# A change to a kernel

A Trainium2 kernel in Tile. Each change is traced through the code before it is run; then its result is given, and at the end why.

## The inputs

From the reference program:

~~~python
D_MODEL = 2048
BATCH = 1
SEQ = 256
DEPTH = 1
D_MIX = D_MODEL
CONV_W = D_MIX // 2
CONV_GROUPS = 16
GLA_HEADS = 4
GLA_DV = D_MIX - CONV_W
HEAD_V = GLA_DV // GLA_HEADS
GLA_DK = GLA_DV // 2
HEAD_K = GLA_DK // GLA_HEADS
GATE_RANK = 16
GATE_TAU = 16
CHUNK = 64
CONV_K = 3
D_FF = 5632
EPS = 1e-6
D_IN = 3 * CONV_W + 2 * GLA_DK + 2 * GLA_DV + GATE_RANK
kernel_name = "hybrid_conv_gla_convffn_adaln"
_drawn_inputs = setup_inputs
def setup_inputs(seed: int = 0) -> dict:
    key = jax.random.key(seed)
    ks = jax.random.split(key, 20)
    n = jax.random.normal
    f = jnp.float32
    L = DEPTH
    return {
        "x": n(ks[0], (BATCH, SEQ, D_MODEL), f),
        "c": n(ks[1], (BATCH, D_MODEL), f),
        "w_mod": n(ks[2], (L, D_MODEL, 6 * D_MODEL), f) * (0.5 * D_MODEL ** -0.5),
        "b_mod": 0.01 * n(ks[3], (L, 6 * D_MODEL), f),
        "mix_pre_w": 1.0 + 0.05 * n(ks[4], (L, D_MODEL), f),
        "mix_post_w": 1.0 + 0.05 * n(ks[5], (L, D_MODEL), f),
        "w_in": n(ks[6], (L, D_MODEL, D_IN), f) * D_MODEL ** -0.5,
        "conv_w": n(ks[7], (L, CONV_K, CONV_W), f) * CONV_K ** -0.5,
        "gate_w2": n(ks[8], (L, GATE_RANK, GLA_DK), f) * GATE_RANK ** -0.5,
        "gate_b": 0.01 * n(ks[9], (L, GLA_DK), f),
        "gla_norm_w": 1.0 + 0.05 * n(ks[10], (L, HEAD_V), f),
        "w_out": n(ks[11], (L, D_MIX, D_MODEL), f) * D_MIX ** -0.5,
        "ffn_pre_w": 1.0 + 0.05 * n(ks[12], (L, D_MODEL), f),
        "ffn_post_w": 1.0 + 0.05 * n(ks[13], (L, D_MODEL), f),
        "w_up": n(ks[14], (L, D_MODEL, 2 * D_FF), f) * D_MODEL ** -0.5,
        "ffn_conv_w": n(ks[15], (L, CONV_K, 2 * D_FF), f) * CONV_K ** -0.5,
        "w_down": n(ks[16], (L, D_FF, D_MODEL), f) * D_FF ** -0.5,
    }
def setup_inputs(seed=0):
    import zlib
    import numpy as np
    out = dict(_drawn_inputs(seed))
    spreads = {}
    factors = {'b_mod': 3.431,
     'mix_post_w': 3.486,
     'gate_b': 8.0,
     'gla_norm_w': 7.809,
     'ffn_pre_w': 2.985,
     'ffn_post_w': 3.92}
    for name, (base, spread) in spreads.items():
        noise = np.random.default_rng([zlib.crc32(name.encode()), seed]).standard_normal(out[name].shape)
        drawn = base * np.exp(spread * noise) if base else spread * noise
        out[name] = __import__('jax').numpy.asarray(drawn.astype(out[name].dtype))
    for name, factor in factors.items():
        out[name] = (out[name] * factor).astype(out[name].dtype)
    return out
~~~

## The kernel

This version passes the check below. Parts that the changes do not touch are left out, as marked.

~~~python
from contextlib import ExitStack
import concourse.bass as bass
from concourse import mybir
from concourse._compat import with_exitstack
F32 = mybir.dt.float32
F32R = mybir.dt.float32r
BF16 = mybir.dt.bfloat16
U8 = mybir.dt.uint8
AF = mybir.ActivationFunctionType
ALU = mybir.AluOpType
AX = mybir.AxisListType
P = 128
D = 2048
T = 256
KT = D // P
DFF = 5632
EPS = 1e-6
NMIX = 48
HEADS = 4
TAU = 16.0
QS = 128.0 ** -0.5
CHUNKS = (2, 4, 5, 5)
PLAIN = ()
NMASK = 6
XRE = 5
NA = 10
G0 = 3
SQ = 1
LEAD = 2
S0 = 61
R0 = 1
ORD = (5, 0, 11, 16, 1, 12, 6, 17, 2, 13, 7, 18, 3, 14, 8, 19, 4, 15, 9, 20, 10, 21)
NBIG = 20
XLD = (4, 8)
NLD = (9, 13)
GATE = (18, 19, 20, 21)
SILU = (17, 18)
CONV = (9, 12, 13, 15)
MODS = (10, 22, 32, 48, 68)
CHUNK1 = 12
BUSY_TAIL = (15, 16, 17)
F2_AT = (68, 73, 16)
FULL = (5, 9, 13)
FULL1 = ()
FULL2 = ()
NRAW = 6
NHI = 3
NLO = 3
NHF = 3
BUSY = (9, 1, 3)
WSLOT = 4
GATE1 = 4
class Unit:
    def __init__(self, prep, low, mm, fin=()):
        self.prep, self.low, self.mm, self.fin = prep, low, mm, fin
        self.early, self.pre, self.mid, self.late = [], [], [], []
        self.hold = 0
def spread(steps, units):
    places = [p for u in units for p in (u.early, u.mid)]
    for i, f in enumerate(steps):
        places[i * len(places) // len(steps)].append(f)
def drive(units):
    due = {}
    n = len(units)
    for i, u in enumerate(units):
        for f in u.early:
            f()
        if u.hold in (0, 5) and i + 2 < n:
            units[i + 2].prep()
        if u.hold in (0, 3) and i + 1 < n:
            units[i + 1].low()
        for f in u.pre:
            f()
        u.mm()
        for f in u.mid:
            f()
        if u.hold in (1, 2):
            units[i + 2].prep()
        for f in due.pop(i, ()):
            f()
        for f in u.late:
            f()
        for lag, f in enumerate(u.fin):
            due.setdefault(i + 1 + lag, []).append(f)
    for i in sorted(due):
        for f in due[i]:
            f()
@with_exitstack
def layer_kernel(ctx: ExitStack, tc, x, c, w_mod, b_mod, mix_pre_w, mix_post_w, w_in, conv_w, gate_w2, gate_b,
# ... lines 90 to 93 left out
    const = ctx.enter_context(tc.tile_pool(name="const", bufs=1))
    small = ctx.enter_context(tc.tile_pool(name="small", bufs=1))
    big = ctx.enter_context(tc.tile_pool(name="big", bufs=NBIG))
    wts = ctx.enter_context(tc.tile_pool(name="wts", bufs=2))
    dram = ctx.enter_context(tc.tile_pool(name="dram", bufs=1, space=bass.MemoryType.DRAM))
    psp = ctx.enter_context(tc.tile_pool(name="psp", bufs=8, space=bass.MemoryType.PSUM))
    uid = [0]
    def nm(s):
        uid[0] += 1
        return f"{s}_{uid[0]}"
    def slot(shape, dt=F32):
        return big.tile(shape, dt, tag="big", name=nm("big"))
    def bank(shape):
        return psp.tile(shape, F32, tag="ps", name=nm("ps"))
    def col(n, name, dt=F32):
        return const.tile([P, n], dt, tag=name, name=name)
    def raw_tile(shape):
        return wts.tile(shape, F32, tag="raw", name=nm("raw"), bufs=NRAW)
    def stt(o, a, s, b, op0=ALU.mult, op1=ALU.add):
        nc.vector.scalar_tensor_tensor(o, a, s, b, op0=op0, op1=op1)
    def high(raw, shape):
        hi = wts.tile(shape, F32R, tag="wh", name=nm("wh"), bufs=NHI)
        nc.scalar.copy(hi, raw)
        return hi
    def low(raw, hi, shape):
        lo = wts.tile(shape, F32R, tag="wl", name=nm("wl"), bufs=NLO)
        nc.vector.tensor_sub(lo, raw, hi.bitcast(F32))
        return lo
# ... lines 122 to 131 left out
    def mod_steps(s0, n, a, w, nj, lag=0):
        accs, cur, rows = [], {}, []
        def use(j, r):
            stt(cur["acc"], r, c_act[:, j:j + 1], cur["acc"])
        def step(j):
# ... lines 137 to 139 left out
            if j == 0:
                acc = cur["acc"] = (slot([P, n, w]) if n * w <= 1024 else
                                    wts.tile([P, n, w], F32, tag="macc", name=nm("macc"), bufs=2))
                accs.extend(acc[:, s, :] for s in range(n))
                nc.gpsimd.memset(acc, 0.0)
                nc.gpsimd.dma_start(acc[0:1, :, :], b_mod_v[:, s0:s0 + n, a:a + w])
            m = nj if j < KT - nj or nj < 4 else 2
            if j % m == 0:
# ... lines 148 to 156 left out
        return accs, [lambda j=j: step(j) for j in range(KT + lag)]
    W0 = CHUNKS[0] * P
    first_acc = slot([P, 2, W0])
    first_b = slot([1, 2, W0])
    first_rows = {}
    def first_load(j, m, tile):
        r = tile([P, m, 2, W0])
        for s in range(2):
            nc.sync.dma_start(r[:, :, s, :], w_mod_v[:, j:j + m, s, 0:W0])
        for i in range(m):
            first_rows[j + i] = r[:, i, :, :]
    def first_step(j):
        cj = c_act[:, j:j + 1]
        if j == 0:
            nc.vector.tensor_scalar_mul(first_acc, first_rows[j], cj)
        else:
            stt(first_acc, first_rows[j], cj, first_acc)
        if j == 3:
            nc.vector.tensor_add(first_acc[0:1], first_acc[0:1], first_b)
    ident = col(P, "ident")
    nc.gpsimd.dma_start(ident, ident_in)
    nc.gpsimd.dma_start(first_b, b_mod_v[:, 0:2, 0:W0])
    ones = col(P, "ones")
    nc.gpsimd.memset(ones, 1.0)
    ones_r = col(P, "ones_r", F32R)
    nc.vector.tensor_copy(ones_r, ones)
    busy_r = slot([P, 4, P], F32R)
    nc.vector.tensor_copy(busy_r, ones.unsqueeze(1).to_broadcast([P, 4, P]))
    def keep_busy(n):
        ps = bank([P, 4, P])
        for i in range(n):
            nc.tensor.matmul(ps, ones_r, busy_r, start=i == 0, stop=i == n - 1)
    xs = [[None, None], [None, None]]
    NSV = 58
    sv_r = const.tile([NSV, P], F32, tag="sv_r", name="sv_r")
    sv = col(NSV, "sv")
    def small_columns():
        ps = bank([P, NSV])
        nc.tensor.transpose(ps, sv_r, ident[:NSV, :NSV])
        nc.vector.tensor_copy(sv, ps)
    pre_c, fpre_c = sv[:, 0:16], sv[:, 16:32]
    def conv_c(k, o):
        return sv[:, 32 + k * 8 + o:33 + k * 8 + o]
    fcw = const.tile([P, 3, 88], F32, tag="fcw", name="fcw")
    def load_fcw():
        fr = slot([88, 3, P])
        nc.gpsimd.dma_start(fr, ffn_conv_w.rearrange("l k (o p) -> (l o) k p", p=P))
        ps = bank([P, 3, 88])
        for k in range(3):
            nc.tensor.transpose(ps[:, k, :], fr[:, k, :], ident[:88, :88])
        nc.scalar.copy(fcw, ps)
    gla = {}
    alr_w = const.tile([P, KT, 16], F32, tag="alr_w", name="alr_w")
    def load_small():
        nc.gpsimd.dma_start(sv_r[0:16, :], mix_pre_w.rearrange("l (o p) -> (l o) p", p=P))
        nc.gpsimd.dma_start(sv_r[16:32, :], ffn_pre_w.rearrange("l (o p) -> (l o) p", p=P))
        nc.gpsimd.dma_start(sv_r[32:56, :], conv_w.rearrange("l k (o p) -> (l k o) p", p=P))
        nc.gpsimd.dma_start(sv_r[56:58, :], gla_norm_w.rearrange("l (o p) -> (l o) p", p=P))
    def load_gate():
        gw = gla["w"] = slot([17, 512])
        nc.gpsimd.dma_start(gw[0:16, :], gate_w2[0])
        nc.gpsimd.dma_start(gw[16:17, :], gate_b)
    def load_x(t):
        for h in range(2):
            xs[t][h] = slot([P, 1024])
            nc.sync.dma_start(xs[t][h], x[t * P:(t + 1) * P, h * 1024:(h + 1) * 1024])
    masks = const.tile([P, NMASK, P], U8, tag="masks", name="masks")
    def load_masks():
        masks_f = slot([P, NMASK, P])
        nc.gpsimd.dma_start(masks_f, masks_in)
        nc.gpsimd.tensor_copy(masks, masks_f)
    reset = col(T, "reset")
    nc.gpsimd.memset(reset, 1.0)
    for i in range(4):
        nc.gpsimd.memset(reset[:, i * 64:i * 64 + 1], 0.0)
    def split_acc(accs):
        n = len(accs)
        hi = wts.tile([P, n, 2048 // n], F32R, tag="wh", name=nm("wh"), bufs=NHI)
        lo = wts.tile([P, n, 2048 // n], F32R, tag="wl", name=nm("wl"), bufs=NLO)
        for s in range(n):
            nc.scalar.copy(hi[:, s, :], accs[s])
        for s in range(n):
            nc.vector.tensor_sub(lo[:, s, :], accs[s], hi[:, s, :].bitcast(F32))
            accs.append((hi[:, s, :], lo[:, s, :]))
    def mod_columns(accs, n, pre, tagname):
        ash = const.tile([P, 2 * n], F32, tag=tagname, name=nm("ash"))
        st = {}
        def products(tiles=None):
            r = ones if len(accs) == 2 else ones_r
            if "ps" not in st:
                st["ps"] = bank([P, 4 * n + P])
            for o in (range(2 * n) if tiles is None else tiles):
                cs = slice((o % n) * P, (o % n + 1) * P)
                terms = (accs[o // n],) if len(accs) == 2 else accs[2 + o // n]
                for j, t in enumerate(terms):
                    nc.tensor.matmul(st["ps"][:, 2 * o:2 * o + P], t[:, cs], r, start=j == 0, stop=j == len(terms) - 1)
        def columns():
            nc.vector.tensor_copy(ash[:, :n], st["ps"][:, 0:2 * n:2])
            stt(ash[:, n:], st["ps"][:, 2 * n:4 * n:2], 1.0, pre, ALU.add, ALU.mult)
        return ash, products, columns
    def mod_rows(accs, post, tiles):
        parts = []
        def load():
            parts.extend(tiles())
            for h, g in enumerate(parts):
                nc.gpsimd.dma_start(g, post[:, h * 1024:(h + 1) * 1024].rearrange("a n -> (a n)")
                                    .partition_broadcast(P))
        sums = {}
        def products(h):
            terms, r = (accs[1], ones_r) if len(accs) == 2 else ((accs[0],), ones)
            for q in range(2):
                cs = slice(h * 1024 + q * 512, h * 1024 + (q + 1) * 512)
                ps = sums[h, q] = bank([P, 512])
                for j, term in enumerate(terms):
                    nc.tensor.matmul(ps, r, term[:, cs], start=j == 0, stop=j == len(terms) - 1)
        def used(h):
            for q in range(2):
                s = slice(q * 512, (q + 1) * 512)
                nc.vector.tensor_mul(parts[h][:, s], sums[h, q], parts[h][:, s])
            gpw[h] = parts[h]
        return load, products, used
    def std_of(ss, n, name):
        s1 = small.tile([P, 1], F32, tag=name + "s", name=nm(name))
        nc.vector.tensor_reduce(s1, ss[:, :n], AX.X, ALU.add)
        r = small.tile([P, 1], F32, tag=name + "r", name=nm(name))
        nc.scalar.activation(r, s1, AF.Sqrt, bias=eps_t, scale=1.0 / D)
        return r
    def part_of(ss, n, name):
        b = small.tile([P, 1], F32, tag=name + "b", name=nm(name))
        if n > 2:
            nc.vector.tensor_reduce(b, ss[:, :n - 1], AX.X, ALU.add)
            nc.vector.tensor_scalar(b, b, 1.0 / D, EPS, op0=ALU.mult, op1=ALU.add)
        else:
            nc.vector.tensor_scalar(b, ss[:, 0:1], 1.0 / D, EPS, op0=ALU.mult, op1=ALU.add)
        return b
    def root_of(ss, n, b, name):
        r = small.tile([P, 1], F32, tag=name + "r", name=nm(name))
        nc.scalar.activation(r, ss[:, n - 1:n], AF.Sqrt, bias=b, scale=1.0 / D)
        return r
    def rstd_of(ss, n, name):
        r = std_of(ss, n, name)
        nc.vector.reciprocal(r, r)
        return r
    def warm_sqrt():
        w = small.tile([P, 1], F32, tag="warm", name=nm("warm"))
        nc.scalar.activation(w, eps_t, AF.Sqrt)
    def square_sum(src, dst):
        jk = wts.tile([P, 512], BF16, tag="junk", name=nm("junk"), bufs=1)
        nc.scalar.activation(jk[:, :src.shape[-1]], src, AF.Square, accum_out=dst)
    def norm_squares(t, name):
        ss = small.tile([P, 4], F32, tag=name + "ss", name=nm(name))
        for h in range(4):
            square_sum(xs[t][h // 2][:, (h % 2) * 512:(h % 2 + 1) * 512], ss[:, h:h + 1])
        return ss
    def turn_norm(src, kts, ps=None, ts=(0, 1)):
        ps = ps or bank([P, 2, T])
        for i, k in enumerate(kts):
            for t in ts:
                nc.tensor.transpose(ps[:, i, t * P:(t + 1) * P], src[t][k // 8][:, (k % 8) * P:(k % 8 + 1) * P], ident)
        return ps
    def modulate(ps, kts, ash, n, base, hf):
        for i, k in enumerate(kts):
            b = k - base
            nc.scalar.activation(hf[:, i, :], ps[:, i, :], AF.Identity,
                                 bias=ash[:, b:b + 1], scale=ash[:, n + b:n + b + 1])
    def act_high(kts, hf, hts):
        j, i0, m = kts[0] // 2, kts[0] % 2, len(kts)
        if j not in hts:
            hts[j] = slot([P, 2, 2, T], F32R)
        d, src = hts[j][:, i0:i0 + m, :, :], hf[:, :m, :]
        nc.scalar.copy(d[:, :, 0, :], src)
        return d, src
    def act_low(d, src):
        nc.vector.tensor_sub(d[:, :, 1, :], src, d[:, :, 0, :].bitcast(F32))
    def hf_tile():
        return wts.tile([P, 2, T], F32, tag="hf", name=nm("hf"), bufs=NHF)
    def pairs(a, b):
        res = []
        while a < b:
            e = min(b, a - a % 2 + 2)
            res.append(tuple(range(a, e)))
            a = e
        return res
    bounds = [0]
    for n in CHUNKS:
        bounds.append(bounds[-1] + n)
    names = ("cb0", "cb1", "cc0", "cc1", "cx0", "cx1", "q", "k", "v0", "v1", "r0", "r1")
    proj = {}
    alr = const.tile([17, T], F32, tag="alr", name="alr")
    nc.gpsimd.memset(alr, 1.0)
    hts, h32 = {}, {}
    hf0 = slot([P, CHUNKS[0], T])
    written, left = set(), {}
    def evac(ci, pair, ps):
        name = names[pair // 2]
        if name not in proj:
            proj[name] = slot([P, 4, T])
        dst = proj[name][:, (pair % 2) * 2:(pair % 2) * 2 + 2, :]
        if pair not in written:
            written.add(pair)
            nc.scalar.activation(dst, ps, AF.Copy, scale=QS if name == "q" else 1.0)
        elif name == "q":
            stt(dst, ps, QS, dst)
        else:
            nc.vector.tensor_add(dst, dst, ps)
    def modulate_chunk(ci, ash, early=None):
        k0, k1 = bounds[ci], bounds[ci + 1]
        kept = []
        def at_once():
            n = CHUNKS[0]
            for kts in pairs(k0, k1):
                ps, hf = early.pop(0), hf0[:, kts[0]:kts[-1] + 1, :]
                d = hts[kts[0] // 2] = slot([P, 2, 2, T], F32R)
                ab = [(ash[:, n + k:n + k + 1], ash[:, k:k + 1]) for k in kts]
                for i, (a, b) in enumerate(ab):
                    nc.scalar.activation(d[:, i, 0, :], ps[:, i, :], AF.Identity, bias=b, scale=a)
                for i, (a, b) in enumerate(ab):
                    nc.vector.tensor_scalar(hf[:, i, :], ps[:, i, :], a, b, op0=ALU.mult, op1=ALU.add)
                    h32.setdefault(ci, {})[kts[i]] = hf[:, i, :]
                act_low(d, hf)
                kept.append((kts, hf, None))
        def first():
            if early:
                at_once()
                return
            for kts in pairs(k0, k1):
                ps = turn_norm(xs, kts)
                hf = hf_tile()
                modulate(ps, kts, ash, CHUNKS[ci], k0, hf)
                for i, k in enumerate(kts):
                    h32.setdefault(ci, {})[k] = hf[:, i, :]
                kept.append((kts, hf, act_high(kts, hf, hts)))
        def second():
            for kts, hf, parts in kept:
                if parts:
                    act_low(*parts)
                for i, k in enumerate(kts):
                    gate_terms.append((k, hf[:, i, :]))
        return first, second
    gate_terms, gate_ps = [], []
    def gate_products():
        ps = bank([P, T])
        for i, (k, h) in enumerate(gate_terms):
            nc.tensor.matmul(ps[:16, :], alr_w[:, k, :], h, start=i == 0, stop=i == len(gate_terms) - 1)
        gate_ps.append((ps, gate_terms[0][0] == 0))
        gate_terms.clear()
    def gate_sum():
        ps, is_first = gate_ps.pop(0)
        if is_first:
            nc.vector.tensor_copy(alr[:16, :], ps[:16, :])
        else:
            nc.vector.tensor_add(alr[:16, :], alr[:16, :], ps[:16, :])
    def in_units(ci):
        k0, n = bounds[ci], CHUNKS[ci]
        if ci == 0:
            groups = [tuple(range(g, g + 4)) for g in list(range(0, 24, 4)) + list(range(44, 20, -4))]
        elif ci == 1:
            groups = [tuple(range(g, g + 4)) for g in list(range(24, 48, 4)) + list(range(0, 24, 4))]
        elif ci == 2:
            groups = [tuple(range(g, g + 3)) for g in list(range(21, -1, -3)) + list(range(45, 23, -3))]
        else:
# ... lines 418 to 420 left out
            groups += [(40, 41, 42), (43, 44, 45), (46, 47)]
        keep = ((12, 13, 14, 15), (8, 9, 10, 11), (12, 13, 14), ())[ci]
        banks, done, begun, more = {}, {}, {}, {}
        def unit(tiles, plain, by_parts=False):
            m = len(tiles)
            cur = {}
            def prep():
                r = slot([P, n, m * P]) if ci == 0 and tiles[0] < 4 * WSLOT else raw_tile([P, n, m * P])
                nc.sync.dma_start(r, w_in[k0 * P:(k0 + n) * P, tiles[0] * P:(tiles[-1] + 1) * P]
                                  .rearrange("(k p) n -> p k n", p=P))
                cur["w"] = (r,) if plain else (high(r, [P, n, m * P]),)
                cur["r"] = r
            def lows():
                if not plain:
                    cur["w"] += (low(cur["r"], cur["w"][0], [P, n, m * P]),)
            def mm():
# ... lines 437 to 441 left out
                if by_parts:
                    for j, (wi, xl) in enumerate(((0, 0), (1, 0), (0, 1))):
                        for kk in range(n):
                            for o, nt in enumerate(tiles):
                                nc.tensor.matmul(banks[nt // 2][:, nt % 2, :], w[wi][:, kk, o * P:(o + 1) * P],
                                                 hts[(k0 + kk) // 2][:, (k0 + kk) % 2, xl, :],
                                                 start=(j == 0 and kk == 0 and nt % 2 == 0),
                                                 stop=(j == 2 and kk == n - 1 and nt % 2 == 1))
                    return
                for o, nt in enumerate(tiles):
                    ps = banks[nt // 2][:, nt % 2, :]
                    cs = slice(o * P, (o + 1) * P)
                    for kk in range(n):
                        k = k0 + kk
                        st = kk == 0 and not begun.get(nt // 2) and not more[nt // 2]
                        sp = kk == n - 1 and begun.get(nt // 2) == 1 and nt // 2 not in keep
                        if plain:
                            nc.tensor.matmul(ps, w[0][:, kk, cs], h32[ci][k], start=st, stop=sp)
                        else:
                            ht = hts[k // 2]
# ... lines 462 to 464 left out
                    begun[nt // 2] = begun.get(nt // 2, 0) + 1
                    if begun[nt // 2] == 2 and nt // 2 in keep:
                        left[nt // 2] = banks[nt // 2]
            def fin():
                for p in dict.fromkeys(nt // 2 for nt in tiles):
                    done[p] = done.get(p, 0) + sum(nt // 2 == p for nt in tiles)
                    if done[p] == 2 and p not in keep:
                        evac(ci, p, banks[p])
            return Unit(prep, lows, mm, [fin])
        return [unit(g, i in (PLAIN, FULL1, FULL2, FULL)[ci], ci == 0 and i == 0) for i, g in enumerate(groups)]
    mts = {}
    def conv_pair(i):
        s = slice((i % 2) * 2, (i % 2) * 2 + 2)
        def first():
            cb, cc, cx = (proj[n + str(i // 2)][:, s, :] for n in ("cb", "cc", "cx"))
            nc.vector.tensor_mul(cc, cc, cx)
            for j in range(2):
                nc.scalar.activation(cx[:, j, :], cc[:, j, :], AF.Copy, scale=conv_c(2, 2 * i + j))
        def second():
            cb, cc, cx = (proj[n + str(i // 2)][:, s, :] for n in ("cb", "cc", "cx"))
            for tap, d in ((1, 1), (0, 2)):
                for j in range(2):
                    stt(cx[:, j, d:], cc[:, j, :T - d], conv_c(tap, 2 * i + j), cx[:, j, d:])
            nc.vector.tensor_mul(cb, cb, cx)
            mts[i] = slot([P, 2, 2, T], F32R)
            nc.scalar.copy(mts[i][:, :, 0, :], cb)
        def third():
            cb = proj["cb" + str(i // 2)][:, s, :]
            nc.vector.tensor_sub(mts[i][:, :, 1, :], cb, mts[i][:, :, 0, :].bitcast(F32))
        return first, second, third
    flat = lambda a: a.rearrange("p h t -> p (h t)")
    halves = lambda a, w: flat(a).rearrange("p (n a w) -> p n a w", a=2, w=w)
    def gla_gate0():
        b = gla["b"] = slot([P, HEADS, T])
        gla["qk"] = [slot([P, HEADS, T]) for _ in range(2)]
        pss = []
        for hh in range(2):
            ps = bank([P, 2, T])
            for i in range(2):
                h = hh * 2 + i
                nc.tensor.matmul(ps[:, i, :], gla["w"][:, h * P:(h + 1) * P], alr, start=True, stop=True)
            pss.append(ps)
        gla["z"] = pss
    def gla_gate1():
        qb, kb = gla["qk"]
        for hh, ps in enumerate(gla["z"]):
            nc.scalar.activation(qb[:, hh * 2:hh * 2 + 2, :], ps, AF.Abs)
        nc.scalar.activation(kb, qb, AF.Exp, scale=-1.0)
    def gla_gate2():
        qb, kb = gla["qk"]
        nc.scalar.activation(qb, kb, AF.Ln, bias=ones[:, 0:1])
    def gla_gate3():
        qb, kb = gla["qk"]
        for hh, ps in enumerate(gla["z"]):
            hs = slice(hh * 2, hh * 2 + 2)
            stt(kb[:, hs, :], ps, 0.0, qb[:, hs, :], ALU.min, ALU.subtract)
    def gla_gate4():
        b, (qb, kb) = gla["b"], gla["qk"]
        for h in range(HEADS):
            nc.vector.tensor_tensor_scan(b[:, h, :], reset, kb[:, h, :], 0.0, ALU.mult, ALU.add)
    def gla_v(t):
        v = gla.setdefault("v", {})
        v[t] = slot([P, 1024])
        for g in range(2):
            ps = bank([P, 4, P])
            for i in range(4):
                nc.tensor.transpose(ps[:, i, :], proj[f"v{g}"][:, i, t * P:(t + 1) * P], ident)
            nc.scalar.copy(v[t][:, g * 512:(g + 1) * 512], ps)
    def gla_s():
        sa = slot([P, 2, HEADS, P])
        gla["s"] = [sa[:, 0, :, :], slot([P, HEADS, P]), sa[:, 1, :, :]]
        nc.gpsimd.memset(sa, 0.0)
    def gla_scores(kb, qb, jt, it):
        ps = bank([P, HEADS, P])
        for h in range(HEADS):
            nc.tensor.matmul(ps[:, h, :], kb[:, h, jt * P:(jt + 1) * P], qb[:, h, it * P:(it + 1) * P],
                             start=True, stop=True)
        return ps
    def mask_of(i):
        return masks[:, i:i + 1, :].to_broadcast([P, HEADS, P])
    def gla_level(lv):
        w = 1 << max(lv, 0)
        pss = []
        def tensors():
            return (gla["b"], gla["qk"][lv % 2], proj["q"], proj["k"])
        def diff():
# ... lines 551 to 553 left out
            if lv < 6:
                v3 = lambda a: flat(a).rearrange("p (n m) -> p n m", m=2 * w)
                r = halves(b, w)[:, :, 0, w - 1:w].to_broadcast([P, 512 // w, 2 * w])
                nc.vector.tensor_sub(v3(kq), v3(b), r)
            elif lv == 6:
                bl, kl = halves(b, w), halves(kq, w)
                r = bl[:, :, 0, w - 1:w].to_broadcast([P, 8, w])
# ... lines 561 to 567 left out
        def decay():
            b, kq, q, k = tensors()
            if lv == 0:
                r = halves(b, 1)
                nc.vector.tensor_sub(halves(kq, 1)[:, :, 1, :], r[:, :, 1, :], r[:, :, 0, :])
                nc.scalar.activation(halves(kq, 1)[:, :, 1, :], halves(kq, 1)[:, :, 1, :], AF.Exp, scale=1.0 / TAU)
            elif lv < 6:
                nc.scalar.activation(halves(kq, w)[:, :, 0, :], halves(kq, w)[:, :, 0, :], AF.Exp, scale=-1.0 / TAU)
                nc.scalar.activation(halves(kq, w)[:, :, 1, :], halves(kq, w)[:, :, 1, :], AF.Exp, scale=1.0 / TAU)
            elif lv == 6:
                kl = halves(kq, w)[:, :, 0, :]
                nc.scalar.activation(kl, kl, AF.Exp, scale=-1.0 / TAU)
# ... lines 580 to 584 left out
        def mult():
            b, kq, q, k = tensors()
            for a, i in ((k, 0), (q, 1)):
                if lv == 0 and i == 0:
                    continue
                d = halves(kq, w)[:, :, i, :]
                nc.vector.tensor_mul(d, d, halves(a, w)[:, :, i, :])
        def products():
            b, kq, q, k = tensors()
            if lv == -1:
                pss.extend(gla_scores(k, q, t, t) for t in range(2))
            elif lv == 7:
                pss.append(gla_scores(kq, kq, 0, 1))
            else:
                pss.extend(gla_scores(k if lv == 0 else kq, kq, t, t) for t in range(2))
        def put():
            s = gla["s"]
            if lv == 7:
                nc.scalar.copy(s[1], pss[0])
                return
            for t, ps in enumerate(pss):
                if lv >= 4:
                    for j0 in range(0, P, 2 * w):
                        nc.scalar.copy(s[2 * t][j0:j0 + w, :, j0 + w:j0 + 2 * w], ps[j0:j0 + w, :, j0 + w:j0 + 2 * w])
                else:
                    nc.vector.copy_predicated(s[2 * t], mask_of(lv + 1), ps)
        return diff, decay, mult, products, put
    def gla_out():
        st = {}
        def outputs():
            v, s = gla["v"], gla["s"]
            st["ss"] = small.tile([P, 2 * HEADS], F32, tag="gss", name="gss")
            st["ps"] = []
            for t in range(2):
                for g in range(2):
                    ps = bank([P, 2, 256])
                    for i in range(2):
                        h = g * 2 + i
                        hs = slice(h * 256, (h + 1) * 256)
                        if t == 0:
                            nc.tensor.matmul(ps[:, i, :], s[0][:, h, :], v[0][:, hs], start=True, stop=True)
                        else:
                            nc.tensor.matmul(ps[:, i, :], s[1][:, h, :], v[0][:, hs], start=True, stop=False)
                            nc.tensor.matmul(ps[:, i, :], s[2][:, h, :], v[1][:, hs], start=False, stop=True)
                    st["ps"].append(ps)
        def norms():
            ss = st["ss"]
            for t in range(2):
                for h in range(HEADS):
                    square_sum(st["ps"][2 * t + h // 2][:, h % 2, :], ss[:, t * 4 + h:t * 4 + h + 1])
            rs = small.tile([P, 2 * HEADS], F32, tag="grs", name="grs")
            nc.scalar.activation(rs, ss, AF.Sqrt, bias=eps_t, scale=1.0 / 256)
            nc.vector.reciprocal(rs, rs)
            st["rs"] = rs
        def scaled():
            rs = st["rs"]
            st["o"] = []
            for t in range(2):
                o = slot([P, 4, 256])
                for h in range(HEADS):
                    nc.scalar.activation(o[:, h, :], st["ps"][2 * t + h // 2][:, h % 2, :], AF.Copy,
                                         scale=rs[:, t * 4 + h:t * 4 + h + 1])
                st["o"].append(o)
        def turn(e2):
            st[e2] = ps = bank([P, 2, T])
            for i in range(2):
                for t in range(2):
                    nc.tensor.transpose(ps[:, i, t * P:(t + 1) * P], st["o"][t][:, e2, i * P:(i + 1) * P], ident)
        def gate(e2):
            r = proj[f"r{e2 // 2}"][:, (e2 % 2) * 2:(e2 % 2) * 2 + 2, :]
            for i in range(2):
                stt(r[:, i, :], st[e2][:, i, :], sv[:, 56 + i:57 + i], r[:, i, :], ALU.mult, ALU.mult)
            mts[4 + e2] = slot([P, 2, 2, T], F32R)
            nc.scalar.copy(mts[4 + e2][:, :, 0, :], r)
        def gate_low(e2):
            r = proj[f"r{e2 // 2}"][:, (e2 % 2) * 2:(e2 % 2) * 2 + 2, :]
            act_low(mts[4 + e2], r)
        return outputs, norms, scaled, turn, gate, gate_low
    def gate_silu(g):
        nc.scalar.activation(proj[f"r{g}"], proj[f"r{g}"], AF.Silu)
    ssy = [small.tile([P, 4], F32, tag=f"ssy{t}", name=f"ssy{t}") for t in range(2)]
    zs = [[None, None], [None, None]]
    gpw = [None, None]
    def z_square(t, n, ps):
        square_sum(ps, ssy[t][:, n:n + 1])
    def z_value(t, n, ps):
        if zs[t][n // 2] is None:
            zs[t][n // 2] = slot([P, 1024])
        cs = slice((n % 2) * 512, (n % 2 + 1) * 512)
        nc.vector.tensor_mul(zs[t][n // 2][:, cs], ps, gpw[n // 2][:, cs])
    def dense(ps, a, i, t, w, kk, ns, st, sp):
        ts_ = slice(t * P, (t + 1) * P)
        nc.tensor.matmul(ps, a[:, i, 0, ts_], w[0][:, kk, ns], start=st, stop=False)
        nc.tensor.matmul(ps, a[:, i, 0, ts_], w[1][:, kk, ns], start=False, stop=False)
        nc.tensor.matmul(ps, a[:, i, 1, ts_], w[0][:, kk, ns], start=False, stop=sp)
    def out_units(nh):
        pss, ws = {}, {}
        def block(k, t, n):
            dense(pss[t, n], mts[k // 2], k % 2, t, ws[k // 2], k % 2, slice(n * 512, (n + 1) * 512), k == 0, k == 15)
        def unit(k2):
            cur = {}
            def prep():
                r = raw_tile([P, 2, 1024])
                nc.sync.dma_start(r, w_out[k2 * 256:(k2 + 1) * 256, nh * 1024:(nh + 1) * 1024]
                                  .rearrange("(k p) n -> p k n", p=P))
                cur["w"] = (high(r, [P, 2, 1024]),)
                cur["r"] = r
            def lows():
                cur["w"] += (low(cur["r"], cur["w"][0], [P, 2, 1024]),)
# ... lines 694 to 707 left out
            def fin(parts=((0, 0), (0, 1), (1, 0), (1, 1)), what="sv"):
                for t, n in parts:
                    if "s" in what:
                        z_square(t, nh * 2 + n, pss[t, n])
                    if "v" in what:
                        z_value(t, nh * 2 + n, pss[t, n])
# ... lines 714 to 718 left out
    def ffn_stages(og, mode, pss):
# ... lines 720 to 722 left out
        def taps(o0):
            for tap, d in ((1, 1), (0, 2)):
                for o in range(o0, o0 + 2):
                    stt(st["c"][:, o, d:], st["u"][o][:, :T - d], fcw[:, tap, ch + o:ch + o + 1], st["c"][:, o, d:])
        def summed(dst):
            for o in range(4):
                nc.scalar.copy(dst[:, o, :], pss[o][:, 1, :])
            for o in range(4):
                nc.vector.tensor_add(dst[:, o, :], dst[:, o, :], pss[o][:, 0, :])
        def first():
            if mode == "part":
# ... lines 734 to 752 left out
        def second():
            if mode == "rest":
                taps(0)
            taps(2)
        def third():
            if val:
                nc.vector.tensor_mul(gs[gi], gs[gi], st["c"])
            else:
                nc.scalar.activation(st["c"], st["c"], AF.Silu)
        def both():
            first()
            second()
        return [first] if mode == "part" else [both, third] if og == 21 else [first, second, third]
    def up_units(og, ks, mode):
        c0 = og * 512 if og < 11 else DFF + (og - 11) * 512
        pss = []
        def unit(k0):
            cur = {}
            def prep():
                r = raw_tile([P, 4, 512])
                nc.sync.dma_start(r, w_up[k0 * P:(k0 + 4) * P, c0:c0 + 512].rearrange("(k p) n -> p k n", p=P))
                cur["w"] = (high(r, [P, 4, 512]),)
                cur["r"] = r
            def lows():
                cur["w"] += (low(cur["r"], cur["w"][0], [P, 4, 512]),)
            def mm():
                wh, wl = cur["w"]
                banks()
                first, last = k0 == ks[0], k0 + 4 > ks[-1]
                apart = k0 == 0 and og == 0
                if apart:
                    for i in range(3):
                        for kk in range(2):
                            for o in range(4):
                                w, xl, half = ((wh, 0, 0), (wl, 0, 1), (wh, 1, 1))[i]
                                nc.tensor.matmul(pss[o][:, half, :], w[:, kk, o * P:(o + 1) * P],
                                                 h2[0][:, kk, xl, :], start=(kk == 0 and i == 0), stop=False)
                for o in range(4):
                    for kk in range(2 * apart, 4):
                        k = k0 + kk
                        cs = slice(o * P, (o + 1) * P)
                        nc.tensor.matmul(pss[o], wh[:, kk, cs], h2[k // 2][:, k % 2, :, :],
                                         start=(first and kk == 0), stop=False)
                        nc.tensor.matmul(pss[o][:, 1, :], wl[:, kk, cs], h2[k // 2][:, k % 2, 0, :],
                                         start=False, stop=(last and kk == 3))
            def banks():
                if not pss:
                    pss.extend(bank([P, 2, T]) for _ in range(4))
                return pss
# ... lines 802 to 805 left out
    NK = DFF // P
    LASTK = 3
# ... lines 808 to 822 left out
    def down_unit(k):
# ... lines 824 to 840 left out
        def lows():
            if k < NK - LASTK:
                cur["w"] += (low(cur["r"], cur["w"][0], [P, 1, 2048]),)
            else:
                for h in range(2):
                    lo = slot([P, 1, 1024], F32R)
                    nc.vector.tensor_sub(lo, cur["r"][:, :, h * 1024:(h + 1) * 1024], down[k][0][h].bitcast(F32))
                    down[k][1].append(lo)
            if k % 2 == 0:
                g = gts[k // 2]
                nc.vector.tensor_sub(g[:, :, 1, :], gs[k // 4][:, k % 4:k % 4 + 2, :], g[:, :, 0, :].bitcast(F32))
        def mm():
            if k < NK - LASTK:
                down[k] = cur["w"]
                todo = {0: [(0, 0)], 1: [(1, 0), (0, 1), (1, 1)]}.get(k, [(k, 0), (k, 1)])
                for kk, t in todo:
                    for n in range(4):
                        if kk == 0:
                            down["ps"][t, n] = bank([P, 512])
                        dense(down["ps"][t, n], gts[kk // 2], kk % 2, t, down[kk], 0,
                              slice(n * 512, (n + 1) * 512), kk == 0, False)
            elif k == NK - 1:
                for t in range(2):
                    for n in range(4):
# ... lines 865 to 891 left out
    load_small()
    chunks = [in_units(ci) for ci in range(len(CHUNKS))]
    e = CHUNKS[0] * P
    rs = {}
    def halves_squared(t):
        ss, jk = small.tile([P, 4], F32, tag=f"n1{t}ss", name=nm("ss")), slot([P, 1024])
        for h in range(2):
            nc.scalar.activation(jk, xs[t][h], AF.Square, accum_out=ss[:, h:h + 1])
        return ss
    def norm_rows(t):
        r = rs[t]
        nc.vector.reciprocal(r, r)
        nc.vector.tensor_scalar_mul(xs[t][0][:, :e], xs[t][0][:, :e], r)
    def rest_of_rows(t):
        nc.scalar.activation(xs[t][0][:, e:], xs[t][0][:, e:], AF.Copy, scale=rs[t])
        nc.scalar.activation(xs[t][1], xs[t][1], AF.Copy, scale=rs[t])
    ss = halves_squared(0)
    for j in range(KT):
# ... lines 910 to 912 left out
        if j in NLD:
            t = NLD.index(j)
            rs[t] = std_of(ss, 2, f"n1{t}")
            if t == 0:
                ss = halves_squared(1)
        if j - 1 in NLD:
            norm_rows(NLD.index(j - 1))
    early = [turn_norm(xs, kts, None, (0,)) for kts in pairs(0, CHUNKS[0])]
    keep_busy(BUSY[0])
    for kts, ps in zip(pairs(0, CHUNKS[0]), early):
        turn_norm(xs, kts, ps, (1,))
    keep_busy(BUSY[1])
    ash, products, columns = mod_columns([first_acc[:, i, :] for i in range(2)], CHUNKS[0], pre_c[:, :CHUNKS[0]], "ash0")
    products()
    keep_busy(BUSY[2])
    chunks[0][0].prep()
    chunks[0][0].low()
    columns()
    first, second = modulate_chunk(0, ash, early)
    first()
    second()
    chunks[0][1].prep()
    chunks[1][2].early.append(lambda: nc.sync.dma_start(alr_w, w_in[:, 6144:6160].rearrange("(k p) n -> p k n", p=P)))
    chunks[0][1].late.append(lambda: rest_of_rows(0))
    chunks[0][3].late.append(lambda: rest_of_rows(1))
# ... lines 938 to 941 left out
    for c in chunks:
        ends.append((ends[-1] if ends else 0) + len(c))
    at, seconds = 0, []
    for ci in range(1, len(CHUNKS)):
        n, us = CHUNKS[ci], chunks[ci - 1]
        st = {}
        st["accs"], steps = mod_steps(0, 2, bounds[ci] * P, n * P, 2 if n <= 4 else 1, 1)
        spread(steps, allin[CHUNK1 if ci == 2 else at:MODS[ci - 1]])
        at = MODS[ci - 1]
        def cols(ci=ci, n=n, st=st):
            st["ash"], products, st["columns"] = mod_columns(st["accs"], n, pre_c[:, bounds[ci]:bounds[ci + 1]], f"ash{ci}")
            products()
        def mod0(ci=ci, st=st):
            st["columns"]()
            st["m"] = modulate_chunk(ci, st["ash"])
            st["m"][0]()
        us[-LEAD].early.append(cols)
        us[-LEAD].late.append(mod0)
        seconds.append((us[-LEAD + 1].late, lambda st=st: st["m"][1]()))
        seconds.append((us[-LEAD + 1].late if ci > 1 else chunks[1][GATE1].mid, gate_products))
        seconds.append((chunks[ci][0 if ci > 1 else GATE1 + 1].mid, gate_sum))
    tail = chunks[-1] + owait
    gacc, gsteps = mod_steps(2, 1, 0, 2048, 1)
    spread(gsteps, [u for i, u in enumerate(allin) if at <= i < MODS[3]])
    load, ones_rows, rows_used = mod_rows(gacc, mix_post_w, lambda: [slot([P, 1024]) for _ in range(2)])
    r0 = 2
    owait[r0].late.append(load)
    for h in range(2):
        owait[r0 + R0 + 1].mid.append(lambda h=h, f=ones_rows: f(h))
        owait[r0 + R0 + 2].late.append(lambda h=h, f=rows_used: f(h))
    f1, fsteps = mod_steps(3, 2, 0, 1024, 1)
    spread(fsteps, [u for i, u in enumerate(allin) if MODS[3] <= i < MODS[4] and i - ends[2] not in BUSY_TAIL])
    for place, f in seconds:
        place.append(f)
    st_f = {}
    def f_columns(i, accs):
        st_f[i], products, columns = mod_columns(accs, 8, fpre_c[:, i * 8:i * 8 + 8], f"ashf{i}")
        products()
        columns()
    chunks[2][0].late.append(load_gate)
    chunks[2][2].late.append(load_masks)
    tail[0].late.append(gla_gate0)
    tail[1].late.append(gla_gate1)
    tail[2].early.append(gla_gate2)
    tail[2].late.append(gla_gate3)
    tail[3].pre.append(gla_gate4)
    levels = [-1, 0, 1, 2, 3, 4, 5, 6, 7]
    tail[3].late.append(gla_s)
    tail[7].late.append(lambda: gla_v(0))
    tail[8].late.append(lambda: gla_v(1))
    for i, lv in enumerate(levels):
        diff, decay, mult, products, put = gla_level(lv)
        if lv >= 0:
            tail[G0 + i].late.append(diff)
            tail[G0 + i + 1].early.append(decay)
            tail[G0 + i + 1].pre.append(mult)
        tail[G0 + i + 2].early.append(products)
        tail[G0 + i + 2].late.append(put)
    outputs, norms, scaled, turn, gate, gate_low = gla_out()
    GO = G0 + len(levels) + 3
    tail[GO].early.append(outputs)
    tail[GO].late.append(norms)
    tail[GO + 1].early.append(scaled)
    for g in range(2):
        tail[SILU[g]].late.append(lambda g=g: gate_silu(g))
    for e in range(4):
        tail[GATE[e]].late.append(lambda e=e: gate(e))
        tail[GATE[e] + 1].pre.append(lambda e=e: gate_low(e))
    for e in range(4):
        tail[GATE[e] - 1].late.append(lambda e=e: turn(e))
    for i, u in enumerate(CONV):
        c0, c1, c2 = conv_pair(i)
        tail[u].late.append(c0)
        tail[u + 1].pre.append(c1)
        tail[u + 1].late.append(c2)
    owait[8].late.append(warm_sqrt)
    for t in range(2):
        owait[XRE + t].late.append(lambda t=t: load_x(t))
    owait[9].late.append(load_fcw)
    A = [0, 11, 1, 12, 2, 13, 3, 14, 4, 15, 5, 16, 6, 17][:NA]
    s1 = [u for og in A for u in up_units(og, range(8), "part")]
    s1[1:3] = s1[2:0:-1]
    s2 = []
    for og in ORD:
        s2 += up_units(og, range(8, 16), "rest") if og in A else up_units(og, range(16), "all")
    hx = [[None, None], [None, None]]
    def second_norm():
        fin, = owait[-1].fin
        owait[-1].fin = []
        products, columns = st_f["c"]
        sums = [small.tile([P, 4], F32, tag=f"n2{t}ss", name=f"n2{t}ss") for t in range(2)]
        def residual(t, ry, qs):
            for q in qs:
                s = slice((q % 2) * 512, (q % 2 + 1) * 512)
                stt(xs[t][q // 2][:, s], zs[t][q // 2][:, s], ry, xs[t][q // 2][:, s])
        def wide_square(t, h, i):
            nc.scalar.activation(zs[t][h], xs[t][h], AF.Square, accum_out=sums[t][:, i:i + 1])
        def narrow_square(t, q, i):
            square_sum(xs[t][q // 2][:, (q % 2) * 512:(q % 2 + 1) * 512], sums[t][:, i:i + 1])
        def diagonal(t, r):
            if t == 0:
                st_f["dg"] = slot([P, 2, P])
            st_f["d", t] = d = st_f["dg"][:, t, :]
            if t == 0:
                nc.scalar.activation(d, ident, AF.Copy, scale=r)
            else:
                nc.vector.tensor_scalar_mul(d, ident, r)
        banks = st_f["ps"] = [bank([P, 2, T]) for _ in range(4)]
        for g, m in ((4, 4), (8, 3), (12, 3)):
            products(range(g, g + 4))
            hold_clock(banks[3], m)
        fin(((0, 0),))
        b = part_of(ssy[0], 4, "ry0")
        fin(((0, 1),))
        ry = root_of(ssy[0], 4, b, "ry0")
        nc.vector.reciprocal(ry, ry)
        fin(((1, 0),), "s")
        residual(0, ry, range(4))
        wide_square(0, 0, 0)
        fin(((1, 0),), "v")
# ... lines 1062 to 1067 left out
        fin(((1, 1),), "v")
        nc.vector.reciprocal(ry, ry)
        residual(1, ry, range(2))
        nc.vector.reciprocal(r0, r0)
        diagonal(0, r0)
        wide_square(1, 0, 0)
# ... lines 1074 to 1080 left out
        r1 = root_of(sums[1], 3, b1, "n21")
        nc.vector.reciprocal(r1, r1)
        diagonal(1, r1)
        st_f["r"] = [r0, r1]
    def hold_clock(ps, n):
        wh = s1[0].weights()
        for _ in range(n):
            nc.tensor.matmul(ps, ones_r, wh[:, 0, :], start=True, stop=True)
    def turn_scaled(j, t):
        for i in range(2):
            k = j * 2 + i
            nc.tensor.matmul(st_f["ps"][j][:, i, t * P:(t + 1) * P], xs[t][0][:, k * P:(k + 1) * P], st_f["d", t],
                             start=True, stop=True)
    def put_away():
        late = small.tile([P, 1], F32, tag="late", name="late")
        nc.gpsimd.tensor_copy(late, st_f["d", 1][:, 0:1])
        for t in range(2):
            for h in range(2):
                if h:
                    scale_part(t, st_f["r"][t])
                away[t, h] = dram.tile([P, 1024], F32, tag=f"away{t}{h}", name=f"away{t}{h}")
                nc.gpsimd.dma_start(away[t, h], xs[t][h])
    def fetch():
        for t in range(2):
            for h in range(2):
                xs[t][h] = slot([P, 1024])
                nc.gpsimd.dma_start(xs[t][h], away[t, h])
    def scale_part(t, r):
        hx[t][1] = slot([P, 1024])
        nc.scalar.activation(hx[t][1], xs[t][1], AF.Copy, scale=r)
    def turned(j):
        k = 8 + j * 2
        st_f[1, j] = turn_norm(hx, (k, k + 1))
    def used(i, j):
        k, ps = i * 8 + j * 2, st_f[i, j] if i else st_f["ps"][j]
        hf = hf_tile()
        if i == 0 and j == 0:
            d = h2[0] = slot([P, 2, 2, T], F32R)
            ash = st_f[0]
# ... lines 1120 to 1122 left out
            for e, (a, b) in enumerate(ab):
                nc.vector.tensor_scalar(hf[:, e, :], ps[:, e, :], a, b, op0=ALU.mult, op1=ALU.add)
            act_low(d, hf)
        else:
            modulate(ps, (k, k + 1), st_f[i], 8, i * 8, hf)
            act_low(*act_high((k, k + 1), hf, h2))
    def norm_part0():
        for j in range(2):
            turn_scaled(j, 1)
        used(0, 0)
        used(0, 1)
        s1[1].prep()
        s1[1].low()
    def norm_part1():
        turn_scaled(2, 1)
        turn_scaled(3, 1)
        s1[2].prep()
        s1[2].low()
        used(0, 2)
        used(0, 3)
    def first_columns():
        st_f[0], *st_f["c"] = mod_columns(f1, 8, fpre_c[:, 0:8], "ashf0")
        st_f["c"][0](range(4))
# ... lines 1146 to 1149 left out
    owait[-1].mid.append(second_norm)
    s1[0].pre.append(norm_part0)
    s1[0].mid.append(norm_part1)
    later = {}
    def f_products(part):
        if part == 0:
            later["c"] = mod_columns(f2, 8, fpre_c[:, 8:16], "ashf1")
            st_f[1] = later["c"][0]
        later["c"][1](range(part * 8, part * 8 + 8))
# ... lines 1159 to 1163 left out
    for j, u in enumerate((s1[18], s1[19], s2[0], s2[1])):
        (s1[17].late if j == 0 else u.early).append(lambda j=j: turned(j))
        u.pre.append(lambda j=j: used(1, j))
    gacc2, gsteps2 = mod_steps(5, 1, 0, 2048, 1)
    spread(gsteps2, s2[4:58])
    def rows2():
        g = wts.tile([P, 2048], F32, tag="macc", name="gpw2", bufs=2)
        return [g[:, 0:1024], g[:, 1024:2048]]
# ... lines 1172 to 1180 left out
_INS = ['x', 'c', 'w_mod', 'b_mod', 'mix_pre_w', 'mix_post_w', 'w_in', 'conv_w', 'gate_w2', 'gate_b', 'gla_norm_w',
        'w_out', 'ffn_pre_w', 'ffn_post_w', 'w_up', 'ffn_conv_w', 'w_down']
_OUTS = [((1, 256, 2048), 'float32')]
def _constants():
    import numpy as np
    j = np.arange(P)[:, None]
    i = np.arange(P)[None, :]
    masks = np.zeros((P, NMASK, P), np.float32)
    masks[:, 0] = i == j
    for lv in range(NMASK - 1):
        w = 1 << lv
        m = (i // (2 * w) == j // (2 * w)) & (i // w % 2 == 1) & (j // w % 2 == 0)
        masks[:, lv + 1] = m
    return {"ident": np.eye(P, dtype=np.float32), "masks": masks}
def build(nc, tc_args=None, arrays=None):
    import concourse.tile as _tile
    args = []
    for name, a in arrays.items():
        args.append(nc.dram_tensor(f"in_{name}_dram", a.shape, mybir.dt.from_np(a.dtype), kind="ExternalInput").ap())
    for i, (shape, dtype) in enumerate(_OUTS):
        args.append(nc.dram_tensor(f"out_{i}_dram", shape, getattr(mybir.dt, dtype), kind="ExternalOutput").ap())
    with _tile.TileContext(nc, **(tc_args or {})) as tc:
        with tc.manual_schedule():
            layer_kernel(tc, *args)
def kernel(**inputs):
    import numpy as np
    import concourse.bacc as bacc
    from concourse.bass_utils import run_bass_kernel_spmd
    arrays = {name: np.ascontiguousarray(inputs[name]) for name in _INS}
    arrays.update(_constants())
    nc = bacc.Bacc("TRN2", target_bir_lowering=False, num_devices=1)
    build(nc, None, arrays)
    r = run_bass_kernel_spmd(nc, [{f"in_{n}_dram": a for n, a in arrays.items()}], core_ids=[0])
    return r.results[0]["out_0_dram"]
~~~

## The check

Each version is built for the chip and then run in the instruction-level simulator with its race detector on. The run must end, and the outputs must be finite and agree with the reference within bounds. A version can fail by a data race, a semaphore race, a deadlock, NaN or inf, wrong values, a read of memory that it has not written, or a refusal by the build. The simulator fills memory that was never written with NaN and refuses most reads of bytes that still belong to an earlier tile. Tile gives a tile its slot at its first write; tiles of one tag take their slots in the order in which the code first writes them, while other ready work may be reordered; a deadlock over slots is found when the kernel is built.

## Change 1, to the kernel above

~~~diff
--- before.py
+++ after.py
@@ -39,6 +39,7 @@
 MODS = (10, 22, 32, 48, 68)
 CHUNK1 = 12
 BUSY_TAIL = (15, 16, 17)
+BY_DMA = ("cc", "cx", "v")
 F2_AT = (68, 73, 16)
 FULL = (5, 9, 13)
 FULL1 = ()
@@ -357,6 +358,10 @@
             nc.scalar.activation(dst, ps, AF.Copy, scale=QS if name == "q" else 1.0)
         elif name == "q":
             stt(dst, ps, QS, dst)
+        elif ci == len(CHUNKS) - 1 and name[:-1] in BY_DMA:
+            away_sum = hf_tile()
+            nc.scalar.copy(away_sum, ps)
+            nc.gpsimd.dma_start(dst, away_sum, accum_op=ALU.add)
         else:
             nc.vector.tensor_add(dst, dst, ps)
     def modulate_chunk(ci, ash, early=None):
@@ -634,10 +639,10 @@
                     square_sum(st["ps"][2 * t + h // 2][:, h % 2, :], ss[:, t * 4 + h:t * 4 + h + 1])
             rs = small.tile([P, 2 * HEADS], F32, tag="grs", name="grs")
             nc.scalar.activation(rs, ss, AF.Sqrt, bias=eps_t, scale=1.0 / 256)
-            nc.vector.reciprocal(rs, rs)
             st["rs"] = rs
         def scaled():
             rs = st["rs"]
+            nc.vector.reciprocal(rs, rs)
             st["o"] = []
             for t in range(2):
                 o = slot([P, 4, 256])
@@ -1001,7 +1006,7 @@
     GO = G0 + len(levels) + 3
     tail[GO].early.append(outputs)
     tail[GO].late.append(norms)
-    tail[GO + 1].early.append(scaled)
+    tail[GO + 1].pre.append(scaled)
     for g in range(2):
         tail[SILU[g]].late.append(lambda g=g: gate_silu(g))
     for e in range(4):
@@ -1011,9 +1016,9 @@
         tail[GATE[e] - 1].late.append(lambda e=e: turn(e))
     for i, u in enumerate(CONV):
         c0, c1, c2 = conv_pair(i)
-        tail[u].late.append(c0)
+        tail[u].late.insert(0, c0)
         tail[u + 1].pre.append(c1)
-        tail[u + 1].late.append(c2)
+        tail[u + (1 if i < 3 else 2)].late.append(c2)
     owait[8].late.append(warm_sqrt)
     for t in range(2):
         owait[XRE + t].late.append(lambda t=t: load_x(t))
~~~

### Trace

1. Hunks in order.
- A new constant `BY_DMA = ("cc", "cx", "v")`.
- `evac`: for the last chunk (ci 3) and cc/cx/v, the vector add becomes a ScalarE copy of `ps` into an `hf_tile()` (tag "hf", `bufs=NHF`, 3), then a GpSimd DMA with `accum_op=ALU.add` into `dst`.
- `norms`/`scaled`: the reciprocal of `rs` moves from `norms` into the start of `scaled`.
- `scaled` moves from `tail[GO + 1].early` to `.pre`.
- Conv: `c0` goes first in `tail[u].late`; `c2` of pair 3 moves from `tail[16].late` to `tail[17].late`.

2. Which names take the branch? `name[:-1]` of "cc0" is "cc", of "v1" is "v"; of "k" it is "", not in the tuple. "q" is caught above it. Chunk 3 covers every pair, and `written` already holds them, so cc, cx and v (pairs 4-11 and 16-19) all go by DMA.

3. Are the operands legal? The source is SBUF F32 [P, 2, T], `dst` is SBUF F32 [P, 2, T], issued from GpSimd. The Trainium skill (DMA page) ties per-element accumulate to GpSimd, and no cast occurs. The same page warns that an accumulate beside another access of the same bytes loses data unless the earlier one is waited for; Tile tracks the accesses of `dst`, and each pair is accumulated once. PSUM is read by ScalarE only. Closed.

4. Who holds the "hf" slots at that moment? `modulate_chunk(3)` runs `first()` with `early` None. `bounds` is [0, 2, 6, 11, 16], and `pairs(11, 16)` gives (11,), (12, 13), (14, 15): three passes of `hf = hf_tile()`. That is three live tiles out of `NHF = 3`.

5. Are these three tiles finished with before chunk 3's evacuations? `gate_products` reads them at the last unit of chunk 2, which is earlier. But `h32.setdefault(ci, {})[k] = hf[:, i, :]` also keeps them. The unit list ends `unit(g, i in (PLAIN, FULL1, FULL2, FULL)[ci], ...)`, and `FULL = (5, 9, 13)` is the entry for ci 3. Units 5, 9 and 13 of chunk 3 are therefore plain and run `nc.tensor.matmul(ps, w[0][:, kk, cs], h32[ci][k], ...)` for kk 0..4, k 11..15. All three hf tiles are read until unit 13's matmuls.

6. When is the fourth hf tile first written? Part of chunk 3's group list is left out, so the exact unit is bounded from its readers. `tail[7].late.append(lambda: gla_v(0))` transposes `proj["v0"]` and `proj["v1"]`, and `tail` begins with `chunks[-1]`. `CONV` begins at 9, so cc0 and cx0 are read at `tail[9].late`. Unless those reads used unfinished sums, the v evacuations come in `drive` no later than unit 7. Each executes `nc.scalar.copy(away_sum, ps)` as the first write of a new hf tile, in code before unit 9's and unit 13's `mm`.

7. Can the copy get a slot? Tags are served in code order from 3 slots, and a tile's release depends on all its accessors. Every slot still belongs to a chunk 3 hf tile whose last reader is unit 13's matmul on TensorE. So the ScalarE copy must wait for unit 13.

8. Can unit 13 run without that copy? `build` runs the kernel under `tc.manual_schedule()`, so ScalarE issues its instructions in the order written. Behind the stuck copy stand the `high(...)` copies of later units' weights (for instance unit 10, not plain), which TensorE needs before it can go on, as `tc.manual_schedule()` keeps TensorE's instructions in the order written too. So unit 13 waits for ScalarE, ScalarE waits for the slot, and the slot waits for unit 13. The cycle is closed, whatever the omitted group order: cc, cx and v cannot all be postponed beyond unit 13, because their readers stand at units 7 and 9.

9. Reciprocal move: `rs` is written by the Sqrt, inverted in `scaled`, then read by the scaled copies. `scaled` is the only reader of `st["rs"]`; `turn(0)` sits at `tail[17].late`. GO = 15, so `scaled` runs at `tail[16].pre`, before `turn`. Closed.

10. Conv: `c0` first in `late` reads proj tiles only, after that unit's `due` fins. `c2` of pair 3 at `tail[17].late` writes the low half of `mts[3]`; its reader order lies in `out_units` and the left-out `owait` lines, so nothing is concluded. `cb1`, its source, has no later writer shown.

11. Forecast: the conv and reciprocal moves show no fault. The certain fault on every schedule is the hf pool: three slots pinned by the plain units, a fourth tile asked for before those units run. The build's slot check should report a deadlock before any value is computed.

Verdict before the run: it deadlocks (chance of passing: 4 in 100).

### Result

The version deadlocked.

~~~text
DeadlockException: Deadlock detected!
Tile hf_346_2789 (needed by I-2790, InstTensorCopy from kernel.py::363) is waiting for a slot of tag 'hf' of pool 'wts' (bufs=3); all of that tag's slots are held by hf_304_2420, hf_306_2428, hf_309_2438.
Tile raw_380_3015 (needed by I-3016, InstDMACopy from kernel.py::434) is waiting for a slot of tag 'raw' of pool 'wts' (bufs=6); all of that tag's slots are held by raw_351_2810, raw_356_2834, raw_359_2849, raw_365_2910, raw_368_2925, raw_377_3000.
If the tiles on a line above must be live at the same time, raise bufs= for their tag or give some of them another tag.
  line 1217, in kernel: build(nc, None, arrays)
  line 1207, in build: with _tile.TileContext(nc, **(tc_args or {})) as tc:
~~~

## Trying a fix

Steps 4 to 8 found it: hf_346, written at line 363, awaits hf_304, hf_306, hf_309; raw_380 at 434 is stalled behind that. The staging needs storage no later plain unit pins. The 1024-byte `junk` slot holds one F32 row of T, needing no extra space.

~~~diff
--- before.py
+++ after.py
@@ -360,7 +360,8 @@
             stt(dst, ps, QS, dst)
         elif ci == len(CHUNKS) - 1 and name[:-1] in BY_DMA:
-            away_sum = hf_tile()
-            nc.scalar.copy(away_sum, ps)
-            nc.gpsimd.dma_start(dst, away_sum, accum_op=ALU.add)
+            for j in range(2):
+                away_sum = wts.tile([P, T], F32, tag="junk", name=nm("away_sum"), bufs=1)
+                nc.scalar.copy(away_sum, ps[:, j, :])
+                nc.gpsimd.dma_start(dst[:, j, :], away_sum, accum_op=ALU.add)
         else:
             nc.vector.tensor_add(dst, dst, ps)
~~~

Each staging tile is released by its own accumulating DMA, so no later matmul holds the slot and the hf cycle is gone. The tag keeps its 1024 bytes per partition. The new risk is that ScalarE now waits for GpSimd's queue between halves; the printed GpSimd work there needs only slots freed by earlier code. The delayed `c2` of pair 3 against left-out `out_units` lines remains uncertain. Passing is more likely than not. Chance of passing: 76 in 100.

The patched version passed the check.

The run confirms that the build finds a slot for every tile and that the values agree; it was not made on a chip. The patch cures the fault. The twelve pairs become 24 copies and 24 accumulates, and with one `junk` slot each copy after the first waits for the transfer before it. The forecast's word on GpSimd slots rested partly on left-out lines. The moved `c2` and reciprocal passed together with this patch.

## Why change 1 failed

A tile's slot is given at its first write, in code order within the tag, and is freed only after every accessor of the tile that held it. The first half comes from the check's description, the second is how Tile releases tiles.

Before the change `evac` used `nc.vector.tensor_add(dst, dst, ps)` and took no hf tile, so tiles held until the last plain unit held up no evacuation.

On a chip. The build stops while the instructions are being ordered, so no program exists and nothing reaches a chip.

The trace in hindsight. The forecast was right by the right cause. Steps 4 to 8 decided it, and the message bears them out.

One wording is too narrow: step 10 says that `c0` reads proj tiles only, but it also writes `cc` and `cx` and reads `sv` through `conv_c`. This has no part in the failure.

Step 6 inferred the unit of the first evacuation from its readers, because part of the group list is left out; the message settles that the copy came too early. Step 8's "for instance unit 10" is an illustration; the stalled raw tile makes the waiting weight copies likely.

The order and the values in steps 3, 9 and 10, on the accumulate and the moved calls, were not tested by the failing build. The patched version keeps all of them, with each pair's accumulate split into two disjoint halves, and passes; so the later `c2` of pair 3, on which step 10 concluded nothing, still met its readers in time.

To carry over. When a change takes a tile from an existing tag for a new use, list the last reader of each tile already holding that tag's slots, including readers reached through a dictionary such as `h32`, and check that at least one slot of the tag is free or comes free without waiting for the new first write.
